# A change to a kernel

A Trainium2 kernel in raw Bass. Each change is traced through the code before it is run; then its result is given, and at the end why.

## The inputs

From the reference program:

~~~python
D_MODEL = 1024
BATCH = 1
SEQ = 256
DEPTH = 2
PLE_DIM = 256
DIFF_HEADS = 8
DIFF_HEAD_DIM = 64
DIFF_V_DIM = 2 * DIFF_HEAD_DIM
MLA_HEADS = 8
MLA_Q_RANK = 384
MLA_KV_RANK = 256
MLA_NOPE_DIM = 64
MLA_ROPE_DIM = 32
MLA_V_DIM = 64
ROPE_THETA = 10000.0
REL_BUCKETS = 32
REL_MAX_DIST = 128
DENSE_FF = 2816
N_EXPERTS = 8
TOP_K = 2
EXPERT_FF = 3584
EXPERT_BLOCK = 128
Q_BLOCK = 128
EPS = 1e-5
DEEPNORM_ALPHA = (2.0 * DEPTH) ** 0.25
DEEPNORM_BETA = (8.0 * DEPTH) ** -0.25
N_DENSE = (DEPTH + 1) // 2
N_MOE = DEPTH // 2
DIFF_Q_COLS = DIFF_HEADS * 2 * DIFF_HEAD_DIM
DIFF_K_COLS = DIFF_HEADS * 2 * DIFF_HEAD_DIM
DIFF_V_COLS = DIFF_HEADS * DIFF_V_DIM
GATE_COLS = 2 * D_MODEL
IN_SIZES = (DIFF_Q_COLS, DIFF_K_COLS, DIFF_V_COLS, MLA_Q_RANK, MLA_KV_RANK, MLA_ROPE_DIM, GATE_COLS)
IN_SPLIT_IDX = [sum(IN_SIZES[:j + 1]) for j in range(len(IN_SIZES) - 1)]
IN_COLS = sum(IN_SIZES)
GRID_W = 64
EPS_2 = 1e-6
A_HEADS = 8
A_KV_HEADS = 2
A_HEAD_DIM = 64
A_BLOCK = 128
def setup_inputs(seed=0):
    out = dict(first_inputs(seed))
    for name, value in second_inputs(seed + 1).items():
        if name != "x":
            out[name + "_2"] = value
    return out
def setup_inputs(seed=0):
    import zlib
    import numpy as np
    out = dict(_drawn_inputs(seed))
    spreads = {}
    factors = {'b_gate': 4.847,
     'diff_subln_g': 3.43,
     'mla_q_norm_g': 4.995,
     'mla_kv_norm_g': 7.088,
     'q_norm_g_2': 8.0,
     'k_norm_g_2': 8.0}
    for name, (base, spread) in spreads.items():
        noise = np.random.default_rng([zlib.crc32(name.encode()), seed]).standard_normal(out[name].shape)
        drawn = base * np.exp(spread * noise) if base else spread * noise
        out[name] = jnp.asarray(drawn.astype(out[name].dtype))
    for name, factor in factors.items():
        out[name] = (out[name] * factor).astype(out[name].dtype)
    return out
~~~

## The kernel

This version passes the check below. Parts that the changes do not touch are left out, as marked.

~~~python
import math
from contextlib import ExitStack
from dataclasses import dataclass
import concourse.bass as bass
from concourse import mybir
from concourse.alu_op_type import AluOpType as ALU
F32 = mybir.dt.float32
F32R = mybir.dt.float32r
I32 = mybir.dt.int32
I16 = mybir.dt.int16
ACT = mybir.ActivationFunctionType
AX = mybir.AxisListType
ALPHA = 4.0 ** 0.25
NEG = -1.0e30
# ... lines 15 to 25 stand in the diff
FEW_ROUNDS = [(k_, i_) for k_ in range(2) for i_ in range(2)]
JOINT = {("wo", 0, 1): "m0", ("wo", 1, 1): "m1", ("wo2", 0, 1): "f20", ("wo2", 1, 1): "f21", ("dn", 0, 1): "n1",
         ("dn", 1, 1): "out", ("w2", 1): "f0"}
WEIGHTS = ("w_in", "w_uq", "w_ukv", "w_branch_diff", "w_branch_mla", "w_out", "dense_w1", "dense_w3", "dense_w2", "router_w",
           "expert_w1", "expert_w3", "expert_w2", "w_ple_gate", "w_ple_proj", "w_in_2", "w_o_attn_2", "w_o_dn_2", "w_out_2",
           "w_up_2", "w_down_2", "w_route_gate", "expert_w13")
THIRD = 344
OF_EXPERT = 42
ORDER = [(a_, r_) for r_ in range(4) for a_ in range(2)]
class Dry:
    def __getattr__(self, name):
        return self.same
    def same(self, *a, **k):
        return self
    def __enter__(self):
        return self
    def __exit__(self, *a):
        return False
    def __gt__(self, other):
        return self
    def __le__(self, other):
        return self
    def __add__(self, other):
        return 0
class Counts:
    def __init__(self, new):
        self.new, self.sems, self.n, self.known, self.found = new, {}, {}, None, {}
# ... lines 53 to 59 left out
    def at(self, *key):
        if self.known is None:
            return None, 0
        return self.known[key]
    def counted(self):
        self.known, self.found, self.n = self.found, {}, {}
class Memory:
    def __init__(self, nc, ctx):
# ... lines 68 to 72 left out
        self.raw = [t(f"raw{i}", [128, 2048]) for i in range(NRAW)]
        with ExitStack() as c:
            first = [t(f"w{k}{i}", [128, 2048], F32R, c) for k in ("hi", "lo") for i in range(NHL)]
        with ExitStack() as c:
            self.units = self.raw + [t(f"unit{i}", [128, 2048], F32, c) for i in range(2 * NHL)]
        then = [t(f"w{k}{i}", [128, 2048], F32R) for k in ("hi", "lo") for i in range(NHL)]
        self.hi, self.lo = first[:NHL] + then[:NHL], first[NHL:] + then[NHL:]
# ... lines 80 to 83 left out
        with ExitStack() as first:
            self.first(t, hl, first)
# ... lines 86 to 92 left out
    def first(self, t, hl, c):
# ... lines 94 to 96 left out
        with ExitStack() as c0:
# ... lines 98 to 100 left out
            self.oa, self.ob = t("oa", [128, 2, 1024], F32, c0), t("ob", [128, 2, 512], F32, c0)
            with ExitStack() as c1:
# ... lines 103 to 107 left out
                with ExitStack() as cm:
# ... lines 109 to 111 left out
                    self.own, self.dt = t("own", [128, 5], F32, cm, "right"), t("dt", [128, 4, 2, 8], F32R, cm, "right")
# ... lines 113 to 131 left out
            gap = t("gap", [128, 4, 2, 512], F32, c0, "right")
            self.m = t("m", [128, 2, 1024], F32, c0)
            self.oaT, self.mT = hl("oaT", [128, 8, 256], c0), hl("mT", [128, 8, 256], c0)
            self.lg, self.lb = t("lg", [128, 1024], F32, c0), t("lb", [128, 1024], F32, c0)
        with ExitStack() as c0:
            self.y0 = t("y", [128, 2, 1024], F32, c0)
            with ExitStack() as c1:
                self.pf, self.pTe, self.gE, self.gP = self.ple(t, hl, c1)
            with ExitStack() as c1:
                self.hT = hl("hT", [128, 22, 256], c1)
                self.tmp, self.sgm = t("tmp", [128, 1024], F32, c1), t("sgm", [128, 1024], F32, c1)
                self.fg, self.fb = t("fg", [128, 1024], F32, c1), t("fb", [128, 1024], F32, c1)
    def ple(self, t, hl, c):
        g = t("gE", [128, 2, 512], F32, c)
        return (t("pf", [128, 2, 256], F32, c), hl("pTe", [128, 2, 256], c), g, t("gP", [128, 2, 2, 512], F32, c))
    def latent(self, t, hl, cm):
        with ExitStack() as c:
            self.cq, self.ck = t("cq", [128, 2, 384], F32, c), t("ck", [128, 2, 288], F32, c)
            self.qr, self.kk = t("qr", [128, 2, 768], F32, c), t("kk", [128, 2, 8, 96], F32, c)
            with ExitStack() as c2:
                self.gq, self.gk = t("gq", [128, 384], F32, c2), t("gk", [128, 256], F32, c2)
                self.cqT, self.ckT = hl("cqT", [128, 3, 256], c2, "right"), hl("ckT", [128, 2, 256], c2, "right")
            self.qTm, self.kTm = t("qTm", [96, 8, 256], F32, cm, "right"), t("kTm", [96, 8, 256], F32, cm, "right")
            self.ra = t("ra", [128, 4, 8, 16], F32, c)
    def moe(self, t, hl, c):
        self.y1 = t("y", [128, 2, 1024], F32, c)
        with ExitStack() as c0:
            self.gate, self.mask = t("gate", [128, 2, 8], F32, c0), t("mask", [128, 2, 8], F32, c0)
            self.cnt, self.ids = t("cnt", [1, 1], I32, c0), t("ids", [1, 8], I32, c0)
            self.oh, self.here = t("oh", [128, 3, 2, 8], F32, c0), t("here", [128, 2, 8], F32, c0)
# ... lines 162 to 168 stand in the diff
            self.sel, self.selgT = t("sel", [128, 2, 256], F32, c0), t("selgT", [128, 2, 256], F32, c0)
            t("apart3", [128, 512], F32, c0)
            with ExitStack() as c1:
                self.pf1, self.pTe1, self.gE1, self.gP1 = self.ple(t, hl, c1)
                self.lgt, self.rv = t("lgt", [128, 2, 8], F32, c1), t("rv", [128, 8], F32, c1)
                self.ky = t("ky", [128, 2, 8], F32, c1)
                t("apart4", [128, 2, 2, 8], F32, c1)
                self.mm, self.kx = t("mm", [128, 2, 2], F32, c1), t("kx", [128, 2], F32, c1)
                self.g12, self.tri = t("g12", [128, 3, 2], F32, c1), t("tri", [128, 2, 128], F32, c1)
                self.ri, self.rf = t("ri", [128, 4, 8], F32, c1), t("rf", [128, 3, 2], F32, c1)
                self.off7 = t("off7", [128, 2, 2], F32, c1)
                self.of, self.dealt = t("of", [128, 3, 2, 8], F32, c1), t("dealt", [128, 6, 8, 8], F32, c1)
# ... lines 181 to 190 stand in the diff
            with ExitStack() as c1:
                self.bd = t("bd", [128, 2, 32], F32, c1)
                self.qkv = t("qkv", [128, 3, 2, 512], F32, c1)
                self.mk, self.ng = t("mk", [128, 18, 64], F32, c1), t("ng", [128, 64], F32, c1)
                with ExitStack() as c2:
                    self.grid(t, hl, c2)
                with ExitStack() as c2:
                    self.delta(t, c2)
            self.md, self.obT3 = t("md", [128, 2, 1024], F32, c0), hl("obT2", [128, 4, 256], c0)
            self.mT2 = hl("mT2", [128, 8, 256], c0)
        self.hT2 = hl("hT2", [128, 22, 256], c)
        self.cwf, self.sgf = t("cwf", [128, 44, 3], F32, c), t("sgf", [128, 4, 256], F32, c)
        self.ci = [t("ci0", [128, 4, 258], F32, c)]
        with ExitStack() as c0:
            self.gn, self.hrm = t("gn", [128, 1024], F32, c0), t("hrm", [128, 2, 1024], F32, c0)
        self.ci += [t("ci1", [128, 4, 258], F32, c)]
        self.co = [[t(f"co{k}{n}", [128, 4, 256], F32, c) for k in range(2)] for n in range(2)]
    def grid(self, t, hl, c):
        self.ob2 = t("ob2", [128, 2, 512], F32, c)
        self.sqd = t("sqd", [128, 16, 64], F32, c)
        self.sgd = self.sqd[:, :, :].rearrange("p (c k) n -> p c (k n)", c=4)
        with ExitStack() as c1:
            self.qk, self.sqa = t("qka", [128, 2, 10, 64], F32, c1), t("sqa", [128, 4, 320], F32, c1)
            self.gr, self.gg = t("gr", [128, 2, 2, 32], F32, c1), t("gga", [128, 2, 64], F32, c1)
            self.va = t("va", [128, 2, 2, 64], F32, c1)
            self.cw, self.cin = t("cw", [128, 12, 5], F32, c1), [t(f"cin{k}", [128, 4, 260], F32, c1) for k in range(2)]
            self.cv = [t("cv", [128, 4, 256], F32, c1)] * 2
            self.cv.append(self.cin[1][:, :, 2:258])
# ... lines 219 to 227 left out
        self.S = [t(f"S{k}", [128, 2, 4, 64], F32, c) for k in range(2)]
# ... lines 229 to 235 left out
class Gemm:
    def __init__(self, stage, x, W, form, kt, n0, w, needs=()):
        self.stage, self.x, self.form, self.kt, self.n0, self.w, self.needs = stage, x, form, kt, n0, w, needs
        self.split = self.fresh = self.early = None
        if form == "b":
            self.units = [(W, 0, kt, n0 + c, min(256, w - c)) for c in range(0, w, 256)]
        elif form == "m":
            self.units = [(W, k, 2, n0, w) for k in range(0, kt, 2)]
        else:
            self.units = [(W, k, min(4, kt - k), n0, w) for k in range(0, kt, 4)]
class Plan:
    def __init__(self, a, m, lead=True):
        self.a, self.m, self.slot, self.gemms, self.order = a, m, {}, {}, []
        for i in range(2):
            self.mixer(i)
            self.ffn(i)
        for l in range(2):
            self.mixer2(l)
            self.ffn2(l)
        self.units, self.unit, self.end, self.whole, self.before = [], {}, [], [], []
        held, hold, hold_low = set(JOINT.values()), 0, 0
        self.end_low = []
        for step in self.order:
            late = step[0] in ("ln", "rms", "out") and step[1] in held
            if step[0] == "u":
                self.unit[step[1:]] = len(self.units)
                self.whole.append(self.gemms[step[1]].form == "m")
                self.units.append(self.gemms[step[1]].units[step[2]])
                late = step[1] in JOINT and step[2] == len(self.gemms[step[1]].units) - 1
            if step[0] == "u" and step[1][0] == "zb" and step[1][2] == 1:
                hold = 1 + step[2]
            elif step[0] in ("kq", "qkT"):
                hold = 1 if step[0] == "kq" else 0
            if step[0] in ("kq", "lq"):
                hold_low = 1 if step[0] == "kq" else 0
# ... lines 271 to 285 stand in the diff
                user[b] = u
        self.last = self.order.index(("u", ("e2", 7), 13))
        self.next_block = self.unit[("e2", 7), 13] + 1
        self.split = {g.split for g in self.gemms.values()} | {"m0", "m1"}
    def gemm(self, key, *args):
        self.gemms[key] = Gemm(*args)
        return [("u", key, j) for j in range(len(self.gemms[key].units))]
    def mixer(self, i):
        a, m = self.a, self.m
        W = a["w_in"][i]
        xt = [("xT", f"{'xf'[i]}0", 1)]
        job = []
        for nm, n0 in (("q", 0), ("k", 1024)):
            for cb in range(2):
                job += self.gemm((nm, i, cb), "qkv", m.xT, W, "b", 8, n0 + 512 * cb, 512, xt)
        for cb in range(2):
            job += self.gemm(("v", i, cb), "qkv", m.xT, W, "a", 8, 2048 + 512 * cb, 512, xt)
        o = self.order
        far, bias = lambda *n: [("far", k) for k in n], lambda *n: [("bias", k) for k in n]
        cq = self.gemm(("cq", i), "mla", m.xT, W, "a", 8, 3072, 384, xt)
        ck = self.gemm(("ck", i), "mla", m.xT, W, "a", 8, 3456, 288, xt)
        uq = self.gemm(("uq", i, 0), "mla", m.cqT, a["w_uq"][i], "a", 3, 0, 512, [("cqT", i)])
        uq += self.gemm(("uq", i, 1), "mla", m.cqT, a["w_uq"][i], "a", 3, 512, 256, [("cqT", i)])
        ukv = self.gemm(("ukv", i, 0), "mla", m.ckT, a["w_ukv"][i], "a", 2, 0, 512, [("ckT", i)])
        ukv += self.gemm(("ukv", i, 1), "mla", m.ckT, a["w_ukv"][i], "a", 2, 512, 512, [("ckT", i)])
        if i == 1:
            self.gemms["cq", i].split = "f0"
# ... lines 313 to 339 left out
        for cb in (2, 3, 0, 1):
            job += self.gemm(("g", i, cb), "gate", m.xT, W, "a", 8, 3744 + 512 * cb, 512, xt)
        for cb in range(2):
# ... lines 343 to 359 left out
        for cb in range(2):
            o += self.gemm(("bd", i, cb), "merge", m.oaT, a["w_branch_diff"][i], "a", 8, 512 * cb, 512,
                           [("oaT", i, 0), ("oaT", i, 4)])
        self.gemms["bd", i, 0].early = True
        o += [("mT", i, 0), ("mT", i, 1)]
        for cb in range(2):
# ... lines 366 to 368 left out
        o += [("ln", f"m{i}")]
    def ffn(self, i):
# ... lines 371 to 373 left out
        for cb in range(2):
            if i == 0:
                pg.append(self.gemm(("pg", i, cb), "ple", m.xT, a["w_ple_gate"][i], "a", 8, 512 * cb, 512, xt))
# ... lines 377 to 393 left out
        o += [("ln", f"f{i}")]
    def moe(self):
        a, m, o = self.a, self.m, self.order
        for ex in range(8):
# ... lines 398 to 400 left out
            for cb in range(7):
                o += self.gemm(("e13", ex, cb), "moe", m.xe, W13, "m", 8, 1024 * cb, 1024, [("xe", ex, 0), ("xe", ex, 1)])
# ... lines 403 to 411 left out
            e2 = self.gemm(("e2", ex), "moe", m.hTe, W2, "m", 28, 0, 1024, [])
            o += e2[0:2] + [("across", ex, 6)] + e2[2:] + ([("scatter", 0), ("scatter", 1), ("finish",)] if ex == 7 else [])
    def mixer2(self, l):
# ... lines 415 to 419 left out
        for j in range(3):
            din.append(self.gemm(("dc", l, j), "conv", m.xT, W, "b", 8, 768 + 512 * j, 512, xt))
# ... lines 422 to 429 left out
        tap = lambda j, *k: [("tap", l, j, k_) for k_ in k]
# ... lines 431 to 443 left out
        for cb in range(2):
            o += self.gemm(("od", l, cb), "merge2", m.obT3, a["w_o_dn_2"][l], "a", 4, 512 * cb, 512, [("odT", l)])
        o += [("mdT", l, 0), ("mdT", l, 1)]
        for cb in range(2):
# ... lines 448 to 484 left out
        for cb in range(6):
# ... lines 486 to 494 left out
class Engine:
    def __init__(self, k, e):
        self.e, self.p, self.m, self.a, self.c = e, k.plan, k.m, k.a, k.counts
        self.at = k.counts.at
# ... lines 499 to 513 left out
    def slots(self, ex):
        return FEW.get(ex, SLOTS)
# ... lines 516 to 527 left out
    def step(self, j):
        self.j = j
        n = min(self.ends()[j] + AHEAD, len(self.p.units))
# ... lines 531 to 536 left out
    def more(self):
        self.ahead(min(self.ends()[self.j] + 1 + AHEAD, len(self.p.units)))
# ... lines 539 to 561 left out
class Tensor(Engine):
# ... lines 563 to 566 left out
    def state(self):
        return super().state(), self.n, set(self.open), list(self.free), list(self.used)
    def restore(self, state):
        super().restore(state[0])
        self.n, self.open, self.free, self.used = state[1], set(state[2]), list(state[3]), list(state[4])
# ... lines 572 to 603 left out
    def do(self, step):
        what, a = step[0], step[1:]
        if what == "u":
            self.unit(*a)
# ... lines 608 to 652 left out
        elif what == "ln" or what == "rms":
# ... lines 654 to 705 left out
    def joint(self, g):
        G, n = self.p.gemms[g], len(self.p.gemms[g].units)
# ... lines 708 to 710 left out
        for t in range(2):
            c = slice(t * 128, t * 128 + 128)
            for j in (n - 2, n - 1):
                u = self.p.unit[g, j]
                _, k0, kc, n0, w = self.p.units[u]
# ... lines 716 to 724 left out
            done = [("unit", u - 1), ("unit", u), ("full",) + g] if t else []
            ins.then_inc(*self.up("mm_" + G.stage, ("full",) + g + (t,), *done))
        self.close(*g)
    def unit(self, g, j):
        if g in JOINT and j >= len(self.p.gemms[g].units) - 2:
            if j == len(self.p.gemms[g].units) - 1:
                self.joint(g)
            return
        G, u = self.p.gemms[g], self.p.unit[g, j]
        if G.form == "m":
            self.whole(g, j)
            return
        _, k0, kc, n0, w = self.p.units[u]
        (xh, xl), kt, last = G.x, G.kt, j == len(G.units) - 1
# ... lines 739 to 742 left out
        early = j == 0 and G.early
        if early:
            self.e.wait_ge(*self.at("hiT", *G.needs[0]))
        elif len(G.needs) == len(G.units):
# ... lines 747 to 773 left out
        else:
            tiles = range(2)
            if early:
# ... lines 777 to 807 left out
        if last:
            ins.then_inc(*self.up("mm_" + G.stage, ("unit", u), ("full",) + g, ("full",) + g + (1,)))
            self.close(*g)
        else:
            ins.then_inc(*self.up("mm_" + G.stage, ("unit", u)))
# ... lines 813 to 820 left out
    def normed(self, tag, t):
        if tag[0] == "n" or tag[0:2] == "f2":
            self.tile("ln", self.m.hrm, tag, t, ("rms", tag, t, 0), ("rms", tag, t, 1))
        elif tag != "f1":
            self.tile("ln", self.m.x, tag, t, *([("ld", "x", t)] * 2 if tag == "x0" else [("ln", tag, t, c) for c in range(2)]))
# ... lines 826 to 844 left out
    def distances(self, i):
# ... lines 846 to 851 left out
        for j in range(4 if i < 8 else 8):
            k = 16 * i + 4 * j if i < 8 else 32 * (i - 8) + 4 * j
            own = m.pick[:, k:k + 4, :].rearrange("p g j -> p (g j)")
            if i < 8:
                ins = e.matmul(ps[:, 256 * j:256 * j + 256], own, m.nT[:, 0:256], start=True, stop=True)
            else:
                ins = e.matmul(ps[:, 128 * j:128 * j + 128], own, m.nT[:, 256:384], start=True, stop=True)
# ... lines 859 to 942 left out
    def weight(self, g, j):
        return self.m.units[self.p.land[self.p.unit[g, j]]][:, :].rearrange("p (k c n) -> p k c n", k=2, c=2)
# ... lines 945 to 958 left out
    def whole(self, g, j):
        e, m, G, u = self.e, self.m, self.p.gemms[g], self.p.unit[g, j]
        ex, pair, last = g[1], g[0] == "e13", j == len(G.units) - 1
# ... lines 962 to 970 left out
        if not pair and j % 2 == 0:
            e.wait_ge(*self.at("hTd" if self.tiles == 1 else "hTe", ex, j // 2))
# ... lines 973 to 977 left out
        elif pair:
            for t in range(2):
                for q in range(4):
                    if t == 0:
                        e.wait_ge(*self.at("raw", self.p.unit[g, q]))
                    ins = self.both(self.psum(*g), g, q, t)
                    if t and q < 3:
                        ins.then_inc(*self.up("mm_moe", ("unit", self.p.unit[g, q])))
# ... lines 986 to 992 left out
        if last:
            ins.then_inc(*self.up("mm_moe", ("unit", u), ("full",) + g))
# ... lines 995 to 997 left out
        else:
            ins.then_inc(*self.up("mm_moe", ("unit", u)))
# ... lines 1000 to 1023 left out
    def lift(self, ex):
        ps = self.fill(("xe", ex), ("xe", ex, 0), ("xe", ex, 1))
        self.e.wait_ge(*self.at("sel", ex))
        for c in range(2):
            for k in range(4 * c, 4 * c + 4):
                ins = self.chosen(ps, k, 0, self.slots(ex) if self.tiles == 1 else 128)
            ins.then_inc(*self.up("turned_moe", ("full", "xe", ex, c)))
# ... lines 1031 to 1038 left out
    def turn(self, ex):
# ... lines 1040 to 1042 left out
        for s in range(2):
            for q in range(2):
                o = s * 256 + q * 128
                ins = e.transpose(ps[:, o:o + 128], m.selg[:, q, 96 + s * 128:224 + s * 128], m.ident[:, :])
        ins.then_inc(*self.up("turned_moe", ("full", "turn", ex)))
        ps = self.fill(("turn3", ex), ("selgT", ex))
        for i in range(3):
            for q in range(2):
                o = i * 256 + q * 128
                ins = e.transpose(ps[:, o:o + 128], m.selg[:, q, 32 * i:32 * i + 128], m.ident[:, :])
        ins.then_inc(*self.up("turned_moe", ("full", "turn3", ex)))
    def across(self, ex, cb):
        e, m = self.e, self.m
        ps = self.fill(("ac", ex, cb), ("hTd" if self.tiles == 1 else "hTe", ex, cb))
# ... lines 1057 to 1059 left out
        for k in range(4):
            for t in range(2):
                o = k * 256 + t * 128
                ins = e.transpose(ps[:, o:o + 128], m.hb[:, cb % 2, t, k * 128:k * 128 + 128], m.ident[:, :])
        ins.then_inc(*self.c.up("mm_low", ("full", "ac", ex, cb)))
    def scatter(self, q):
# ... lines 1066 to 1075 left out
        for c in range(2):
            out = ps[:, 512 * c:512 * c + 512]
            if self.tiles == 2:
                for s in range(2):
                    ins = e.matmul(out, m.selgT[:, s, tok], m.yb[:, s, 512 * c:512 * c + 512], start=False,
                                   stop=(s == 1), skip_group_check=True)
                continue
            yy = m.yb[:, 0, 0:768].rearrange("p (i c n) -> p i c n", i=3, c=2)
# ... lines 1084 to 1256 left out
    def delta_scan(self, what, l, step, n):
        e, m, N = self.e, self.m, (l, step, n)
        first, S = step == 0 and n == 0, m.S[n % 2]
# ... lines 1260 to 1262 left out
        if what == "s1":
            if first:
# ... lines 1265 to 1286 left out
        if first:
# ... lines 1288 to 1298 left out
        if first:
# ... lines 1300 to 1303 left out
        for h in range(8):
            for d in range(2):
                ins = e.matmul(ps[rows[d], w(h):w(h) + 64], m.qkT[step ^ d][d][rows[d], h * 64:h * 64 + 64],
                               m.u[n][rows[d], h * 64:h * 64 + 64], start=first, stop=first or h > 5)
# ... lines 1308 to 1330 left out
class Scalar(Engine):
    def weights(self, u):
        _, _, kc, _, w = self.p.units[u]
        n = kc * w
        if self.p.whole[u]:
            return
        self.e.wait_ge(*self.at("raw", u))
        if self.p.before[u] >= 0:
            self.e.wait_ge(*self.at("unit", self.p.before[u]))
        self.e.activation(self.m.hi[self.pair(u)][:, 0:n], self.m.raw[self.p.land[u]][:, 0:n], ACT.Copy) \
# ... lines 1341 to 1344 left out
    def root(self, key):
        n = {"cq": (0, 2), "ck": (2, 4), "ln": (0, 1), "rms": (12, 13), "dn": (0, 16), "gn8": (0, 8), "gn2": (0, 2),
             "qk": (0, 32), "out": (0, 16)}[key[0]]
        t = key[2] if key[0] in ("ln", "rms") else 0
# ... lines 1349 to 1351 left out
    def do(self, step):
        e, m, what, a = self.e, self.m, step[0], step[1:]
        if what == "u":
            g, G = a[0], self.p.gemms[a[0]]
            if a[1] == len(G.units) - 1:
# ... lines 1357 to 1414 left out
        elif what == "ln":
# ... lines 1416 to 1425 left out
        elif what == "lift":
            e.wait_ge(*self.at("full", "xe", a[0], 0))
            n = self.slots(a[0]) if self.tiles == 1 else 128
            e.activation(m.xe[:, 0:4, 0:n], bands(self.psum("xe", a[0]), 8)[:, 0:4, 0:n], ACT.Copy) \
                .then_inc(*self.up("a_moe", ("xe", a[0], 0)))
        elif what == "upper" and self.tiles == 2:
            e.wait_ge(*self.at("full", "xu", a[0]))
            e.activation(m.xe[:, :, 128:256], bands(self.psum("xu", a[0]), 8), ACT.Copy) \
# ... lines 1434 to 1440 left out
        elif what == "across" and self.tiles == 2:
            ex, cb = a
            e.wait_ge(*self.at("full", "ac", ex, cb))
            e.activation(m.hTe[:, 4 * cb:4 * cb + 4, :], bands(self.psum("ac", ex, cb), 4), ACT.Copy) \
                .then_inc(*self.c.up("a_low", ("hTe", ex, cb)))
# ... lines 1446 to 1471 left out
        elif what == "gt":
            e.wait_ge(*self.at("full", "gt", *a))
            e.activation(m.pT2[:, a[1] % 2, :, :], bands(self.psum("gt", *a)), ACT.Copy) \
                .then_inc(*self.up("a_grid", ("gt",) + a))
        elif what == "obT2":
            self.high("grid", ("obT2",) + a, bands(self.psum("obT2", *a), 4), m.oaT2[0][:, :, :])
        elif what == "qkn":
            self.root(("qk", a[0]))
        elif what in ("dd", "de", "kq", "qkT", "t0", "lq", "du", "s2"):
            self.delta(what, *a)
        elif what == "zsig":
            e.wait_ge(*self.at("ev", "zb", *a, 1))
            e.activation(m.zs[:, :, :], m.odn[:, :, :, :].rearrange("p t h n -> p t (h n)"), ACT.Sigmoid) \
                .then_inc(*self.up("a_delta", ("zsg",) + a))
        elif what == "dend":
            self.root(("out", a[0]))
        elif what == "odT":
            e.wait_ge(*self.at("full", "odT", *a))
            for y, b, q in MIXED:
                e.activation(blocks_of(m.obT3[0])[:, :, q], mixed(self.psum("odT", *a))[:, :, y, b], ACT.Copy) \
                    .then_inc(*self.up("hi_merge2", ("hiT", "odT", y) + a))
        elif what == "mdT":
            self.high("merge2", ("mdT",) + a, bands(self.psum("mdT", *a), 4), m.mT2[0][:, 4 * a[1]:4 * a[1] + 4, :])
        elif what == "fend":
            self.convolved(a[0], 5, 0)
        elif what == "flast":
            self.convolved(a[0], 5, 1)
# ... lines 1499 to 1504 stand in the diff
            e.wait_ge(*self.at(*turned, ex - 1, 6 - cb))
        if self.tiles == 1:
            e.wait_ge(*self.at("full", *g))
            n = self.slots(ex) // 32
            e.activation(m.hb[:, cb % 2, 0, 0:128 * n].rearrange("p (i n) -> p i n", i=n),
                         ps[:, 0:256 * n].rearrange("p (i c n) -> p i c n", i=n, c=2)[:, :, 0, :], ACT.Silu) \
                .then_inc(*self.up("a_moe", ("hbs", ex, cb)))
            return
        e.wait_ge(*self.at("full", "low", *g))
        e.activation(places(m.hb[:, cb % 2, 0, :]), features(ps[:, 0:512]), ACT.Silu).then_inc(*self.c.up("a_low", ("hbslow", ex, cb)))
        e.wait_ge(*self.at("full", *g))
        e.activation(places(m.hb[:, cb % 2, 1, :]), features(ps[:, 0:512]), ACT.Silu).then_inc(*self.up("a_moe", ("hbs", ex, cb)))
    def product(self, g, G):
        e, m, nm = self.e, self.m, g[0]
        if nm in ("bo", "bd", "wo", "w2", "w3", "oat", "od", "wo2", "dn"):
            if nm == "w3":
                cb, n = g[1], G.w // 128
                e.wait_ge(*self.at("ev", "w3", cb))
                e.activation(m.hT[0][:, 4 * cb:4 * cb + n, :],
                             m.tmp[:, 0:2 * G.w].rearrange("p (k n) -> p k n", n=256), ACT.Copy) \
                    .then_inc(*self.up("hi_ffn", ("hiT", "hT", cb)))
            return
        ps = self.psum(*g)
        if nm == "g":
            return
        if nm == "e13":
# ... lines 1531 to 1559 left out
        elif nm == "pg":
            if g[2]:
                e.wait_ge(*self.at("py", g[1], 0))
            e.activation(m.gE[:, :, :], bands(ps), ACT.Sigmoid).then_inc(*self.up("a_ple", ("ev",) + g))
        elif nm == "pr":
# ... lines 1565 to 1567 left out
            else:
                e.wait_ge(*self.at("py", 1, c - 1))
            e.activation(m.gE1[:, :, o:THIRD], bands(ps)[:, :, o:THIRD], ACT.Sigmoid).then_inc(*self.up("a_ple", ("ev",) + g))
        elif nm == "e2":
# ... lines 1572 to 1574 left out
            if self.tiles == 1 and ex == 7:
                ins = e.activation(m.yb[:, 0, 0:512], ps[:, 0:512], ACT.Copy)
            elif self.tiles == 1:
                n = 8 * self.slots(ex)
                ins = e.activation(m.yb[:, 0, 0:n], ps[:, 0:n], ACT.Copy)
            else:
                ins = e.activation(m.yb[:, 0, :], ps[:, :], ACT.Copy)
                if ex < 7:
                    ins = e.activation(m.yb[:, 1, :], self.psum("e2u", ex)[:, :], ACT.Copy)
            ins.then_inc(*self.up("a_moe", ("ev",) + g))
            if ex < 7:
# ... lines 1586 to 1588 left out
                if self.tiles == 1 and self.slots(ex) == 64:
                    for h in range(2):
                        cols = rows[0:64, :].rearrange("r (i h n) -> r i h n", i=2, h=2)[:, :, h, :]
                        e.dma_start(cols, m.yb[64 * h:64 * h + 64, 0, 0:512].rearrange("p (i n) -> p i n", i=2)) \
                            .then_inc(*self.c.up("stored", ("stored", ex), by=16))
                elif self.tiles == 1:
                    e.dma_start(rows[0:96, 0:768], m.yb[0:96, 0, 0:768]).then_inc(*self.c.up("stored", by=16))
                    e.dma_start(rows[0:96, 768:1024].rearrange("(i p) n -> p i n", p=32),
                                m.yb[96:128, 0, 0:768].rearrange("p (i n) -> p i n", i=3)) \
                        .then_inc(*self.c.up("stored", ("stored", ex), by=16))
                else:
                    for t in range(2):
                        for c in range(2):
                            cols = rows[128 * t:128 * t + 128, :].rearrange("r (i c n) -> r c i n", i=4, c=2)[:, c]
                            e.dma_start(cols, m.yb[:, t, 512 * c:512 * c + 512].rearrange("p (i n) -> p i n", i=4)) \
# ... lines 1604 to 1683 left out
    def layernorm(self, tag):
        self.root(("ln", tag, 0))
# ... lines 1686 to 1689 left out
        self.root(("ln", tag, 1))
        if tag in JOINT.values():
            self.more()
        if tag != "f1":
            self.tile_high(tag, 1)
    def tile_high(self, tag, t, stage="ln"):
# ... lines 1696 to 1699 left out
    def rms(self, tag):
# ... lines 1701 to 1712 left out
        for t in range(2):
# ... lines 1714 to 1716 left out
            if t == 1:
                self.more()
            self.tile_high(tag, t)
    def squares(self, t):
        for c in range(2):
            self.e.wait_ge(*self.at("ln", "f1", t, c))
# ... lines 1723 to 1777 left out
class Vector(Engine):
    def ends(self):
        return self.p.end_low
    def weights(self, u):
        _, _, kc, _, w = self.p.units[u]
        n = kc * w
        if self.p.whole[u] or u - self.p.next_block in (0, 1):
            return
        self.e.wait_ge(*self.at("hi", u))
        self.e.tensor_tensor(self.m.lo[self.pair(u)][:, 0:n], self.m.raw[self.p.land[u]][:, 0:n],
# ... lines 1788 to 1802 left out
    def do(self, step):
        e, m, what, a = self.e, self.m, step[0], step[1:]
        if what == "u":
            g, G = a[0], self.p.gemms[a[0]]
            if a[1] == len(G.units) - 1 and (g[0] != "oat" or g[2]):
# ... lines 1808 to 1817 left out
        elif what == "far":
            i = a[0]
            e.wait_ge(*self.at("full", "far", i))
            e.tensor_scalar(m.ge[i % 2], self.psum("far", i)[:, :], m.own[:, 4:5], None, ALU.is_ge) \
# ... lines 1822 to 1865 left out
        elif what == "ln":
# ... lines 1867 to 1887 left out
        elif what == "lift":
            e.wait_ge(*self.at("full", "xe", a[0], 1))
            n = self.slots(a[0]) if self.tiles == 1 else 128
            e.tensor_copy(m.xe[:, 4:8, 0:n], bands(self.psum("xe", a[0]), 8)[:, 4:8, 0:n]) \
                .then_inc(*self.up("d_moe", ("xe", a[0], 1)))
# ... lines 1893 to 1972 left out
    def tables(self):
# ... lines 1974 to 1993 left out
        e.wait_ge(*self.at("ld", "own"))
        e.wait_ge(*self.at("ld", "cmask"))
        e.wait_ge(*self.at("full", "step"))
        e.tensor_tensor(m.dtf[:, :, :], self.psum("step")[:, 0:8].unsqueeze(1).broadcast_to([128, 4, 8]),
                        m.own[:, 0:4].unsqueeze(2).broadcast_to([128, 4, 8]), ALU.mult).then_inc(*self.up("d_table"))
# ... lines 1999 to 2033 left out
        c1, c2 = 6.28125, 0.0019350051879882812
# ... lines 2035 to 2161 left out
    def layernorm(self, tag):
# ... lines 2163 to 2169 left out
        for t in range(2):
# ... lines 2171 to 2183 left out
            e.tensor_scalar(r, m.mv[:, t, 1:2], 1.0, 1e-5, ALU.mult, ALU.add).then_inc(*self.up("d_root", ("rs", "ln", tag, t)))
# ... lines 2185 to 2193 left out
            e.wait_ge(*self.at("sqrt", "ln", tag, t))
            e.reciprocal(r, r).then_inc(*self.up("d_ln"))
            e.wait_ge(*self.prev)
            for c in range(2):
                k = slice(512 * c, 512 * c + 512)
                e.scalar_tensor_tensor(x[:, t, k], y[:, t, k], r, b[:, k], ALU.mult, ALU.add) \
                    .then_inc(*self.up("d_ln", ("ln", tag, t), ("ln", tag, t, c)))
        if tag[0] == "m":
            self.more()
        if tag != "f1":
            self.tile_low(tag, 1)
        if tag == "f0":
            self.more()
# ... lines 2207 to 2215 left out
    def tile_low(self, tag, t, stage="ln"):
# ... lines 2217 to 2221 left out
    def product(self, g, G):
# ... lines 2223 to 2228 left out
        if nm == "e2":
            e.wait_ge(*self.at("full", *g))
            if self.tiles == 1:
                ins = e.tensor_copy(m.yb[:, 0, 512:768], ps[:, 512:768])
            else:
                ins = e.tensor_copy(m.yb[:, 1, :], self.psum("e2u", 7)[:, :])
# ... lines 2235 to 2288 left out
        elif nm == "pg":
# ... lines 2290 to 2294 left out
            e.scalar_tensor_tensor(m.y0[:, :, cols], m.x[:, :, cols], ALPHA, gE, ALU.mult, ALU.add) \
                .then_inc(*self.up("d_ple", ("py",) + g[1:]))
        elif nm == "e13":
            ex, cb = g[1:]
            if self.tiles == 1:
                n = self.slots(ex) // 32
                hh = m.hb[:, cb % 2, 0, 0:128 * n].rearrange("p (i n) -> p i n", i=n)
# ... lines 2302 to 2305 left out
                e.transpose(m.hTe[:, 4 * cb:4 * cb + 4, 0:32 * n].rearrange("p s (i n) -> p i s n", i=n),
                            m.hb[:, cb % 2, 0, 0:128 * n].rearrange("p (i s n) -> p i s n", i=n, s=4)) \
                    .then_inc(*self.up("d_turn", ("hTd", ex, cb)))
                return
            hh = m.hb[:, cb % 2]
# ... lines 2311 to 2319 left out
    def gated(self, c):
# ... lines 2321 to 2327 left out
        e.scalar_tensor_tensor(m.y1[:, :, cols], m.x[:, :, cols], ALPHA, gE, ALU.mult, ALU.add) \
            .then_inc(*self.up("d_ple", ("py", 1, c)))
# ... lines 2330 to 2360 left out
    def places(self):
# ... lines 2362 to 2365 left out
        six = lambda x_: x_[:, :, :, :].rearrange("p s t n -> p (s t) n")
        e.wait_ge(*self.prev)
        for k in range(3):
            own = six(m.of)[:, 2 * k:2 * k + 2, :].unsqueeze(2).broadcast_to([128, 2, 8, 8])
            e.tensor_tensor(m.dealt[:, 2 * k:2 * k + 2], own, m.seat[:, :, :].unsqueeze(1).broadcast_to([128, 2, 8, 8]), ALU.mult)
# ... lines 2371 to 2373 left out
        e.reduce_sum(six(m.oh), m.dealt[:, :, :, :], AX.X)
# ... lines 2375 to 2396 left out
    def combine(self, t):
        e, m = self.e, self.m
        for s in range(2):
            e.wait_ge(*self.at("yg", t, s))
            e.wait_ge(*self.prev)
            rows = m.yg[:, s, :].rearrange("p (i c n) -> p c i n", i=4, c=2)
# ... lines 2403 to 2422 left out
    def sort(self):
# ... lines 2424 to 2435 left out
        e.tensor_scalar(m.more[:, 0, :], rank[0:1, :], 5.5, 32.0, ALU.is_gt, ALU.mult)
        e.tensor_tensor(m.seat[:, :, :], cross(rank), wide(m.sort[:, 1, :]), ALU.is_equal).then_inc(*self.up("d_route"))
        e.wait_ge(*self.prev)
        e.tensor_tensor(m.more[:, 1, :], m.more[:, 0, :], m.count[0:1, 0, :], ALU.add).then_inc(*self.up("d_route"))
        e.wait_ge(*self.prev)
        e.tensor_reduce(m.cnt[:, :], m.more[:, 1, :], AX.X, ALU.max).then_inc(*self.up("d_route", ("cnt",)))
# ... lines 2442 to 2445 left out
    def select(self, ex):
# ... lines 2447 to 2450 left out
        else:
            e.wait_ge(*self.at("full", "xe", ex - 1, 1))
# ... lines 2453 to 2457 left out
        for t in range(2):
            if ex == 7:
                e.memset(m.selg[:, t, 0:96], 0.0)
                e.tensor_scalar(m.selg[:, t, 96:352], m.iota[:, :], m.pos[:, t, ex:ex + 1], m.gate[:, t, ex:ex + 1], ALU.is_equal,
# ... lines 2462 to 2465 left out
    def rms(self, tag):
# ... lines 2467 to 2477 left out
        if tag != "n0":
            self.more()
# ... lines 2480 to 2493 left out
    def head_norm(self, sem, key, x3, n, g, sq, o, scale, post, done, first=()):
        e, m = self.e, self.m
        r = m.rs[:, o:o + n]
        e.tensor_tensor(sq, x3, x3, ALU.mult).then_inc(*self.up(sem, *first))
# ... lines 2498 to 2636 left out
    def delta_scan(self, what, l, step, n):
        e, m, N = self.e, self.m, (l, step, n)
        first = step == 0 and n == 0
        old, new = m.S[n % 2], m.S[(n + 1) % 2]
        before = (l, step, 0) if n else (l, 0, 1)
        if what == "s1":
            if first:
# ... lines 2644 to 2661 left out
        if not first:
            e.wait_ge(*self.at("sg", *N))
        for d in range(2):
            if first:
# ... lines 2666 to 2708 left out
class Pool(Engine):
# ... lines 2710 to 2721 left out
    def load(self, key, dst, src):
# ... lines 2723 to 2727 left out
        self.landed.append((self.c.sems[name], self.c.n[name]))
    def rows(self, key, dst, src, n):
        self.load(key, dst, src.broadcast_to([128, n]))
    def run(self):
# ... lines 2732 to 2736 left out
        self.load(("own",), m.own[:, :], a["c_own"])
# ... lines 2738 to 2740 left out
    def do(self, step):
# ... lines 2742 to 2745 left out
        elif what == "lnorm":
# ... lines 2747 to 2749 left out
            for k, nm in enumerate(("lambda_q1", "lambda_k1", "lambda_q2", "lambda_k2")):
# ... lines 2751 to 2763 left out
            self.rows(("lb", i), m.lb[:, :], w["ln_mix_b"][i:i + 1, :], 1024)
        elif what == "mT" and a[1] == 1:
            i = a[0]
            e.wait_ge(*self.at("full", "mT", i, 1))
            self.load(("pf", i), (m.pf if i == 0 else m.pf1)[:, :, :], w["p"][i].rearrange("a (t p) d -> p (a t) d", p=128))
            if i == 0:
                self.rows(("fg", 0), m.fg[:, :], w["ln_ffn_g"][0:1, :], 1024)
                self.rows(("fb", 0), m.fb[:, :], w["ln_ffn_b"][0:1, :], 1024)
                for ex in range(8):
                    blank = w["yd"][256 * ex:256 * ex + 256, :].rearrange("(p s) n -> p (s n)", p=128)
                    self.load(("blank", ex), blank, w["c_blank"])
            else:
                self.rows(("rv",), m.rv[:, :], w["c_rev"], 8)
                self.load(("tri",), m.tri[:, :, :], w["c_tri"])
                self.rows(("iota",), m.iota[:, :], w["c_iota"], 256)
        elif what == "ln" and a[0] == "f0":
            e.wait_ge(*self.at("ln", "f0", 1))
            self.latent_rows(1)
        elif what == "rows":
            e.wait_ge(*self.at("ln", "m1", 1))
            self.load(("sort",), m.sort[:, :, :], w["c_sort"])
        elif what == "fetch":
            t = a[0]
            if t:
                e.wait_ge(*self.at("combined", 0))
            else:
# ... lines 2790 to 2799 stand in the diff
            e.wait_ge(*self.at("full", "e2", 7))
            self.rows(("gn", "n0"), m.gn[:, :], w["norm_mix_g_2"][0:1, :], 1024)
            for u in (self.p.next_block, self.p.next_block + 1):
                _, _, kc, _, wd = self.p.units[u]
                n = kc * wd
                e.wait_ge(*self.at("hi", u))
                e.tensor_tensor(m.lo[self.pair(u)][:, 0:n], m.raw[self.p.land[u]][:, 0:n], m.hi[self.pair(u)][:, 0:n].bitcast(F32), ALU.subtract) \
                    .then_inc(*self.up("p_lo", ("lo", u)))
        elif what == "mdT" and a[1] == 1:
            l = a[0]
            e.wait_ge(*self.at("md", *a))
            self.rows(("gn", f"f2{l}"), m.gn[:, :], w["norm_ffn_g_2"][l:l + 1, :], 1024)
        elif what == "fend" and a[0] == 0:
            e.wait_ge(*self.at("hT2", 0, 5))
            self.rows(("gn", "n1"), m.gn[:, :], w["norm_mix_g_2"][1:2, :], 1024)
        elif what == "cstart":
            l = a[0]
            e.wait_ge(*self.at("xT", f"n{l}", 1))
            self.load(("cw", l), m.cw[:, :, :], w["dn_conv_w_2"][l])
            self.load(("gr", l), m.gr[:, :, :, :], w["c_grid"])
            self.rows(("gg", l, 0), m.gg[:, 0, :], w["q_norm_g_2"][l:l + 1, :], 64)
            self.rows(("gg", l, 1), m.gg[:, 1, :], w["k_norm_g_2"][l:l + 1, :], 64)
            self.rows(("al0", l), m.al[:, 0, :], w["dn_a_log_2"][l].rearrange("(x d) h -> x (d h)", x=1), 16)
            self.rows(("al1", l), m.al[:, 1, :], w["dn_dt_bias_2"][l].rearrange("(x d) h -> x (d h)", x=1), 16)
            self.load(("mk", l), m.mk[:, :, :], w["c_dn"])
            self.rows(("ng", l), m.ng[:, :], w["dn_out_norm_g_2"][l:l + 1, :], 64)
# ... lines 2826 to 2872 left out
    def taken(self, name, key, dst, src, index):
        self.e.indirect_dma_start(dst, None, src, bass.IndirectOffsetOnAxis(ap=index, axis=0)) \
# ... lines 2875 to 2884 left out
                        m.bd[:, t, 8 * d:8 * d + 8].unsqueeze(2).broadcast_to([128, 8, 64]), ALU.mult) \
            .then_inc(*self.up("p_delta", ("Ab", l, t, d)))
    def delta_mask(self, k, l, step, d):
        e, m, K = self.e, self.m, (l, step, d)
        t = step ^ d
        heads = lambda x_: x_.rearrange("p (h n) -> p h n", h=8)
        if k > 1:
            e.wait_ge(*self.at("full", "lq", k - 1, *K))
        elif k == 0:
            e.wait_ge(*(self.at("E", 5, l, 0, d) if step else self.at("Ab", l, t, d)))
        elif step:
            e.wait_ge(*self.at("full", "dT", l, 0, d))
        else:
            e.wait_ge(*self.at("Q0", l, 1, d))
            e.wait_ge(*self.at("Ab", l, 1, d))
        e.tensor_tensor(heads(m.E[d] if k else self.first_inverse(K)), heads(m.A[t][d][:, :]),
                        m.mk[:, 4 + 6 * d + k, :].unsqueeze(1).broadcast_to([128, 8, 64]), ALU.mult) \
            .then_inc(*self.up("p_delta", (("E", k) if k else ("M0",)) + K))
class Sync(Engine):
    def __init__(self, k, e):
        super().__init__(k, e)
        self.out = k.out
    def run(self):
        e, m, p = self.e, self.m, self.p
        e.dma_start(m.ident[:, :], self.a["c_ident"]).then_inc(*self.c.up("ident", ("ld", "ident"), by=16))
        for t in range(2):
            e.dma_start(m.x[:, t, :], self.a["x"][0, t * 128:t * 128 + 128, :]).then_inc(*self.c.up(f"x{t}", ("ld", "x", t), by=16))
# ... lines 2912 to 2917 stand in the diff
            if u == first:
                experts = self.a["units"][o:o + 8 * OF_EXPERT * 128 * kc * w].rearrange("(u p n) -> u p n", p=128, n=kc * w)
            place, j = divmod(u - first, OF_EXPERT)
            if 0 < place < 8 and j == 0:
                e.wait_ge(*self.at("ids"))
                own = e.value_load(self.m.ids[0:1, place:place + 1], min_val=0, max_val=7 * OF_EXPERT)
            if 0 < place < 8:
                src = experts[bass.ds(own + j, 1), :, :].rearrange("u p n -> (u p) n")
            o += 128 * kc * w
            e.dma_start(m.units[b][:, 0:kc * w], src).then_inc(*self.c.up(f"raw{b}", ("raw", u), by=16))
        e.wait_ge(*self.at("ev", "dn", 1, 0))
        for t in range(2):
            e.wait_ge(*self.at("ev", "dn", 1, 1, t))
            e.dma_start(self.out[0, t * 128:t * 128 + 128, :], m.x[:, t, :]).then_inc(*self.c.up("result", ("result",), by=16))
        e.wait_ge(*self.at("result"))
@dataclass
class Kernel:
    plan: Plan
    m: Memory
    a: dict
    out: object
    counts: Counts
def program(nc, a, out):
    with ExitStack() as ctx:
        m = Memory(nc, ctx)
        plan = Plan(a, m)
        size = sum(128 * kc * w for _, _, kc, _, w in plan.units)
        a["units"] = nc.dram_tensor("in_units_dram", (size,), F32, kind="ExternalInput").ap()
        a["yd"] = nc.dram_tensor("rows_y", (2048, 1024), F32, kind="Internal").ap()
        k = Kernel(plan, m, a, out, Counts(lambda n: ctx.enter_context(nc.semaphore(n))))
        for engine in (Tensor, Scalar, Vector, Pool, Sync):
# ... lines 2949 to 2966 left out
    return plan.units
def laid_out(units):
    import numpy as np
    rows = [W[k0 * 128:(k0 + kc) * 128, n0:n0 + w].reshape(kc, 128, w).transpose(1, 0, 2).reshape(-1)
            for W, k0, kc, n0, w in units]
# ... lines 2972 to 2979 left out
def constants():
# ... lines 2981 to 2993 left out
    for low in (True, False):
        for k in range(6):
# ... lines 2996 to 2998 left out
            ms.append(blk & (up % (2 * b) >= b) & (dn % (2 * b) < b))
# ... lines 3000 to 3004 left out
    own = np.zeros((128, 5), f)
    own[:, 0:4] = np.arange(128)[:, None] // 32 == np.arange(4)[None, :]
    own[:, 4] = np.tile([-2] + thresholds()[1:], 4)
    return {"c_step": step, "c_own": own, "c_ident": np.eye(128, dtype=f), "c_invf": invf[None], "c_cmask": cm,
            "c_rev": np.arange(8, 0, -1).astype(f)[None], "c_grid": np.ascontiguousarray(grid),
            "c_blank": np.zeros((128, 2048), f), "c_sort": np.tile(np.stack([[16384.0] + list(range(7, 0, -1)), list(RANKS), [OF_EXPERT * k for k in range(8)]])[None], (128, 1, 1)).astype(f),
# ... lines 3011 to 3040 left out
~~~

## The check

Each version is built for the chip and then run in the instruction-level simulator with its race detector on. The run must end, and the outputs must be finite and agree with the reference within bounds. A version can fail by a data race, a semaphore race, a deadlock, NaN or inf, wrong values, a read of memory that it has not written, or a refusal by the build. The simulator fills memory that was never written with NaN and refuses most reads of bytes that still belong to an earlier tile.

## Change 1, to the kernel above

~~~diff
--- before.py
+++ after.py
@@ -15,11 +15,13 @@
 NRAW = 5
 NHL = 3
 RING = NRAW + 2 * NHL
+EARLY = 4
+MORE = [RING + EARLY + k_ for k_ in range(2)]
 AHEAD = 2
 NLOAD = 8
 SLOTS = 96
-FEW = {2: 64, 6: 64}
-RANKS = (0, 1, 6, 2, 3, 4, 7, 5)
+FEW = {1: 64, 6: 64}
+RANKS = (0, 6, 1, 2, 3, 4, 7, 5)
 ALL = slice(None)
 PARTS = ((0, 0, 256), (1, 256, 128))
 ROUNDS = [(k_, i_) for k_ in range(2) for i_ in range(3)]
@@ -162,7 +164,8 @@
             self.pos = self.oh[:, 2, :, :]
             with ExitStack() as c1:
                 self.fg1, self.fb1 = t("fg", [128, 1024], F32, c1), t("fb", [128, 1024], F32, c1)
-            self.xg, self.yg = t("xg", [128, 2, 1024], F32, c0), t("yg", [128, 2, 1024], F32, c0)
+            more = [t(f"more{k}", [128, 2048], F32, c0) for k in range(2)]
+            self.yg = more[1][:, :].rearrange("p (s n) -> p s n", s=2)
             self.iota, self.idx = t("iota", [128, 256], I16, c0), t("idx", [128, 2], I32, c0)
             self.row, self.gz = t("row", [128, 2, 2], I32, c0), t("gz", [128, 2, 2], F32, c0)
             t("apart5", [128, 8], F32, c0)
@@ -181,10 +184,12 @@
                 self.count, self.ahead = t("count", [128, 2, 8], F32, c1), t("ahead", [128, 8, 8], F32, c1)
                 self.sort, self.seat = t("sort", [128, 3, 8], F32, c1), t("seat", [128, 8, 8], F32, c1)
                 self.idf, self.more = t("idf", [1, 8], F32, c1), t("more", [1, 2, 8], F32, c1)
-            self.hTe, self.hb = t("hTe", [128, 28, 256], F32, c0), t("hb", [128, 2, 2, 512], F32, c0)
-            self.yb = t("yb", [128, 2, 1024], F32, c0)
-            self.xe, self.selg = t("xe", [128, 8, 256], F32, c0), t("selg", [128, 2, 352], F32, c0)
+                self.units += [t(f"early{k}", [128, 2048], F32, c1) for k in range(EARLY)] + more
+            self.hb, self.hTe = t("hb", [128, 2, 2, 512], F32, c0), t("hTe", [128, 28, 256], F32, c0)
+            self.yb, self.selg = t("yb", [128, 2, 1024], F32, c0), t("selg", [128, 2, 352], F32, c0)
             self.selg3 = t("selg3", [128, 3, 256], F32, c0)
+            t("apart6", [128, 1088], F32, c0)
+            self.xe = t("xe", [128, 8, 256], F32, c0)
     def second(self, t, hl, c):
         with ExitStack() as c0:
             self.gm, self.odn = t("gm", [128, 4, 2, 512], F32, c0), t("odn", [128, 2, 8, 64], F32, c0)
@@ -271,15 +276,19 @@
             self.end.append(len(self.units) + (step[0] == "soon") - late - hold - AHEAD * (step[0] == "embed"))
             self.end_low.append(self.end[-1] + hold - max(hold, hold_low))
         self.land, self.prior = [], []
-        user, raws, wholes = {}, 0, sum(self.whole)
+        user, raws, first = {}, 0, self.whole.index(True)
+        own, six = [(first + k) % NRAW for k in range(NRAW)], list(range(NRAW, RING))
+        lands = [RING + k for k in range(EARLY)]
+        for k in range(26):
+            lands += (MORE if k < 23 else []) + own + six
+        self.lent = first + max(k for k, b in enumerate(lands) if b in MORE)
         for u, whole in enumerate(self.whole):
-            m = u - self.whole.index(True)
             halves = [NRAW + u % NHL, NRAW + NHL + u % NHL]
-            if whole and (m % RING >= NRAW or m >= wholes - RING + NRAW):
-                self.land.append(NRAW + (m % RING - NRAW if m < wholes - RING + NRAW else m - wholes + RING - NRAW))
+            if whole:
+                self.land.append(lands[u - first])
             else:
                 self.land.append(raws % NRAW)
-                raws += 1
+            raws += self.land[u] < NRAW
             self.before.append(max(user.get(b, -1) for b in halves))
             self.prior.append(user.get(self.land[u], -1))
             for b in [self.land[u]] + ([] if whole else halves):
@@ -1499,6 +1508,8 @@
     def gate_of_expert(self, g, ps):
         e, m, ex, cb = self.e, self.m, g[1], g[2]
         turned = ("hTd",) if self.tiles == 1 else ("full", "ac")
+        if (ex, cb) == (0, 0):
+            e.wait_ge(*self.at("py", 1, 2))
         if cb > 1:
             e.wait_ge(*self.at(*turned, ex, cb - 2))
         elif ex:
@@ -2790,10 +2801,12 @@
                 e.wait_ge(*self.at("row"))
                 e.wait_ge(*self.at("ld", "blank", 7))
                 e.wait_ge(*self.at("stored" if self.tiles == 1 else "stored_all", 6))
+                e.wait_ge(*self.at("unit", self.p.lent))
             for s in range(2):
                 self.taken(f"yg{s}", ("yg", t, s), m.yg[:, s, :], w["yd"], m.row[:, s, t:t + 1])
         elif what == "gains":
             e.wait_ge(*self.at("full", "e13", 7, 0))
+            e.wait_ge(*self.at("unit", self.p.lent))
             self.rows(("fg", 1), m.fg1[:, :], w["ln_ffn_g"][1:2, :], 1024)
             self.rows(("fb", 1), m.fb1[:, :], w["ln_ffn_b"][1:2, :], 1024)
         elif what == "rms" and a[0] == "n0":
@@ -2912,6 +2925,8 @@
         o, first = 0, p.unit[("e13", 0, 0), 0]
         for u, (_, _, kc, _, w) in enumerate(p.units):
             b, v = p.land[u], p.prior[u]
+            if b >= RING and v < 0:
+                e.wait_ge(*self.at("ln", "m1", 1))
             if v >= 0:
                 e.wait_ge(*self.at("lo" if b < NRAW and not p.whole[v] else "unit", v))
             src = self.a["units"][o:o + 128 * kc * w].rearrange("(p n) -> p n", p=128)
~~~

### Trace

1. Hunks in order.
   - Constants: `EARLY = 4`, `MORE = [15, 16]` (RING = 5 + 6 = 11), `FEW` moves from place 2 to place 1, `RANKS` permuted.
   - Memory: `xg` and `yg` become two 2048-column tiles `more0`/`more1`, with `yg` a view of the second.
   - Memory: four `early` tiles inside the routing scope; `hb`, `hTe`, `selg`, `xe` reordered; `apart6` padding added.
   - Plan: explicit `lands`, `lent`, new `raws` rule.
   - Scalar: wait `("py", 1, 2)` before the first `hb` write.
   - Pool: `("unit", lent)` waits before `yg` and `fg1`/`fb1` loads.
   - Sync: wait `("ln", "m1", 1)` for the first use of a slot >= 11.

2. FEW and RANKS. `m.seat` compares rank with `m.sort[:, 1, :]`, so RANKS is indexed by place. Before, places 2 and 6 held ranks 6 and 7, with 64 slots each. Now places 1 and 6 hold ranks 6 and 7. The guard `rank > 5.5` adds 32 to exactly those counts, so the 96 limit means 64 for them. Place 2 now follows a 64-slot place; `lift` rewrites `m.xe[:, 0:4, 0:n]` with n = 96, so no narrow remainder is read. The store for 64 slots and that for 96 each raise `stored` twice by 16. Consistent.

3. Length of `lands`. Each expert has 7 × 4 + 14 = 42 whole units, 336 in all. The list holds 4 + 23 × 13 + 3 × 11 = 4 + 299 + 33 = 336, so no index runs out. `m.units` has 5 + 6 + 4 + 2 = 17 entries: 11–14 early, 15–16 more. Slot numbers agree with the append order.

4. Raw rotation. Every unit before `first` lands in a raw slot, so `raws == first` there, and `own` begins at `first % 5`. The 26 rounds add 130, a multiple of 5, so the next ordinary unit takes the slot that is next in turn. The last six whole units are slots 5..10, as the old formula placed them, so `before` for the following block is unchanged. `prior` is taken from `user`, whatever the slot, and Sync waits for it. For whole predecessors that is `"unit"`, for ordinary ones in raw slots `"lo"`.

5. Does `early` collide with a live tile? Bytes of the routing scope, from its base: `pf1` 2048, `pTe1` 4096, `gE1` 4096 and `gP1` 8192 give 18432. The small tiles total 4024 unpadded, or 4096 if each of `mm`, `kx`, `g12`, `rf`, `off7` is rounded to 32 bytes. So `early` spans 22528..55296 at most on that rounding. Later tiles: `hb` 0..8192, `hTe` 8192..36864, `yb` ..45056, `selg` ..47872, `selg3` ..50944, `apart6` (4352) ..55296, `xe` 55296..63488. `xe`, written by `lift(0)` before the early weights are read, begins where `early` ends. Disjoint.

6. Is `hb` written while early weights are still read? In the two-tile branch Scalar writes after `("full", "low")`, when the second tile's matmuls still read slots 11–14. `hb` is 0..8192 and `early` starts at 22456 or later, so there is no overlap. `hTe` does overlap, but is written only after the full product, through `hbs` and the transposes. `yb` comes after e2. The printed `selg` writes stand under `if ex == 7`. Writers of `selg3` are not printed; its printed sibling `turn3` reads `selg`.

7. `hb` now lies over `pf1`, `pTe1` and half of `gE1`. Readers: the last `gated` call reads `gE1` and raises `("py", 1, c)`. THIRD = 344 gives c = 0, 1, 2, so the key (1, 2) is the last third. The wait sits ahead of both branches. Could it deadlock? Whole units are contiguous, so all gate weights are multiplied before e13(0, 0). The old `hTe` lay over those same bytes too, so the gating had to precede the first expert products. The exact plan lines for the gating are left out; nothing printed puts it later.

8. Early arrival of weights. The wait for `("ln", "m1", 1)` covers slots 11–16 on first use. The region's previous tenants are the layer-1 mixer's tiles (`m`, `mT`, `lg`, `lb`, ...). `mT` is read by the matmul whose result that layernorm consumes, and `lb` by Vector's last instruction there, whose increment carries the key. Pool's load of `sort`, in the same scope, relies on the same key. Sync stalls here, but ln m1 needs only units before `first`, whose DMAs precede in its queue. No cycle.

9. `more` against `fg1`, `fb1`, `yg`. `fg1` and `fb1` (4096 each) fill `more0` exactly. The last MORE index is 4 + 22 × 13 + 1 = 291, place 6, j = 39, which is e2 unit 11, not the last of its product; the `else` branch records `("unit", u)`. Unit 290 in `more0` is earlier, and the Trainium skill's tensor-engine page says matmuls start and complete in program order, so one wait covers both slots. Both the `gains` and the `fetch` branch wait for it. Fetch at t = 1 follows `combined`. Can that wait hang? Unit 291 depends on nothing Pool does in those branches.

10. Second-half overlays. `gn` is loaded after `full e2 7`. Relative to the moe base it falls at about 53.8–57.9 KB, assuming both scopes start at one base. The routing base is about 31.9 KB, so `hTe` spans about 40.0–68.7 KB. `gn` still lies in `hTe`, whose last reader is e2 7. `hrm` lies there too.

11. Space and names. `more` replaces `xg` plus `yg` byte for byte; the scope peak grows from 59136 to 63488 bytes. The full total cannot be formed, as the permanent tiles are left out. `xg` has no printed reader; unseen lines are not guessed at. Tile name `more` exists beside `more0`/`more1`, all distinct. Six further `raw{b}` semaphores appear; the total count is not printed. Keeping `yg` as a rearranged view is the idiom used with `sgd`.

12. Weighing. No printed line shows a fault. The riskiest access is the early weight DMA into bytes shared with mixer tiles and later with `hTe`. Against the mixer tiles it is closed by `e.wait_ge(*self.at("ln", "m1", 1))`, and the 4352-byte `apart6` keeps `xe` off those bytes. Remaining risks are the unseen space total and an unseen late gating step. The forecast is a pass.

Verdict before the run: it passes the check (chance of passing: 77 in 100).

### Result

The version passed the check. It also gave the right result on a Trainium2 chip.

## Why change 1 passed

A near version failed with a data race:

~~~text
RaceCondition: Single-core race (core 0)
WRITE(rv_137) without proper synchronization with prior op WRITE(mTh_96) which is Activation instruction #356, but this WRITE is only synchronized with Activation instructions through #354. The current op is SDMA packets on SWDGE queue 0 (qPoolDynamic) engines 0,1,2,3,4,5,6,7,8,9,10,11,12,13,14,15 (#53 on engine 0).
Prior Instruction I-4783 : ACT Activation wait:S[turned_merge]>=8 out=[dt.float32r@mTh_96_set+1024:[[2048, 128], [1, 1024]]] in=[dt.float32@ps1_set:[[1024, 128], [1, 1024]], 0, 1, 0] func=ActivationFunctionType.Copy  update:S[hi_merge]++1
[cut]
~~~

From that version to this one:

~~~diff
--- before.py
+++ after.py
@@ -17,5 +17,5 @@
 RING = NRAW + 2 * NHL
 EARLY = 4
-MORE = [RING + EARLY + k_ for k_ in range(3)]
+MORE = [RING + EARLY + k_ for k_ in range(2)]
 AHEAD = 2
 NLOAD = 8
@@ -171,5 +171,5 @@
             t("apart5", [128, 8], F32, c0)
             self.sel, self.selgT = t("sel", [128, 2, 256], F32, c0), t("selgT", [128, 2, 256], F32, c0)
-            more += [t("more2", [128, 2048], F32, c0)]
+            t("apart3", [128, 512], F32, c0)
             with ExitStack() as c1:
                 self.pf1, self.pTe1, self.gE1, self.gP1 = self.ple(t, hl, c1)
@@ -189,4 +189,5 @@
             self.yb, self.selg = t("yb", [128, 2, 1024], F32, c0), t("selg", [128, 2, 352], F32, c0)
             self.selg3 = t("selg3", [128, 3, 256], F32, c0)
+            t("apart6", [128, 1088], F32, c0)
             self.xe = t("xe", [128, 8, 256], F32, c0)
     def second(self, t, hl, c):
@@ -279,8 +280,7 @@
         own, six = [(first + k) % NRAW for k in range(NRAW)], list(range(NRAW, RING))
         lands = [RING + k for k in range(EARLY)]
-        for k in range(24):
-            lands += (MORE if 0 < k <= 21 else MORE[0:3:2] if k == 0 else MORE[2:3]) + own + six
-        lands += MORE[2:3]
-        self.lent = first + max(k for k, b in enumerate(lands) if b in MORE[0:2])
+        for k in range(26):
+            lands += (MORE if k < 23 else []) + own + six
+        self.lent = first + max(k for k, b in enumerate(lands) if b in MORE)
         for u, whole in enumerate(self.whole):
             halves = [NRAW + u % NHL, NRAW + NHL + u % NHL]
~~~

The place most easily broken is the address of the routing scope. On `mT` with i = 1 Pool loads `pf1`, `rv`, `tri` and `iota` behind only `e.wait_ge(*self.at("full", "mT", i, 1))`. That wait says the transposes are done, not that Scalar has copied them into `mT`. So these tiles must not lie over bytes of `mT` that are still being written.

The passing version keeps them where they were. `more = [t(f"more{k}", [128, 2048], F32, c0) for k in range(2)]` takes 2 × 8192 = 16384 bytes, exactly what `xg` and `yg` took. `t("apart3", [128, 512], F32, c0)` stays, and the `early` tiles come last in their scope, so they shift none of these.

The near version put `more2` (8192 bytes) in place of `apart3` (2048), which moves `pf1` through `rv` and `tri` up by 6144 bytes. Its message names the pair: `WRITE(rv_137)` against `WRITE(mTh_96)`, Activation instruction #356, where the load was ordered only through #354. The rule, two writes to the same bytes need an order, comes from the message. That the wait is too early comes from the code.

The trace in hindsight. Step 11 decided it, with "replaces `xg` plus `yg` byte for byte", but used it only for space. No step asked what Pool's `full mT` loads would overwrite if the scope moved; step 8 considered only slots 11–16 and `sort`.

Step 10 is false in "routing base is about 31.9 KB": the printed tiles, padded to 32 bytes, give 31,808, and its own `hTe` span of 40.0–68.7 fits that figure.

Step 7 is false in "`hb` now lies over `pf1`, `pTe1` and half of `gE1`": `ple` makes `gE` before the others, so `hb` (8192 bytes) lies over all of `gE1` (4096), `pf1` (2048) and the first half of `pTe1`.

Other counts hold: 336 lands, last MORE index 291, 4024 small bytes, `early` ending at 55296, peak 63488.

Steps 6, 7, 10 and 11 rested on left-out lines or an assumed base: `selg3` writers, gating order, equal bases, total space and semaphores. The result settles these for this run.

To carry over. When tiles are added to or resized in a nested scope, recount the start of every later tile there, and for each load into them check that its wait covers the last access to the bytes it now occupies, not merely the matmul or transpose before that access.
